# A change to a kernel

A Trainium2 kernel in raw Bass. Each change is traced through the code before it is run; then its result is given, and at the end why.

## The inputs

From the reference program:

~~~python
D_MODEL = 1024
BATCH = 1
SEQ = 512
DEPTH = 1
DEC_BATCH = 8
DEC_SEQ = 8
PAST_LEN = 2048
PAGE_SIZE = 128
M_HEADS = 4
M_HEAD_DIM = 128
M_WIDTH = M_HEADS * M_HEAD_DIM
M_CHUNK = 64
CONV_WIDTH = 4
QK_WIDTH = 2 * M_WIDTH
A_HEADS = 4
A_HEAD_DIM = 128
A_GROUP_WIDTH = A_HEADS * A_HEAD_DIM
WINDOWS = (128, 512, 2048)
DILATIONS = (1, 4, 16)
N_GROUPS = 3
A_OUT_WIDTH = A_GROUP_WIDTH
IN_SPLITS = (QK_WIDTH, M_WIDTH, M_WIDTH, M_HEADS, M_HEADS) + (A_GROUP_WIDTH,) * (3 * N_GROUPS) + (D_MODEL, D_MODEL)
D_IN = sum(IN_SPLITS)
P_HEADS = 8
P_QDIM = 256
P_HALF = P_QDIM // 2
P_NKEYS = 128
P_EXPERTS = P_NKEYS * P_NKEYS
P_TOPK = 16
P_TOKEN_BLOCK = 256
RMS_EPS = 1e-6
kernel_name = 'hybrid_mlstm_dilated_attn_peer_step'
~~~

The reference program's inputs, by name, type and shape:

~~~text
x_prompt: float32 [1, 512, 1024]
x_sample: float32 [8, 8, 1024]
cache_win0_kv: float32 [1, 8, 128, 2, 4, 128]
cache_win1_kv: float32 [1, 8, 512, 2, 4, 128]
cache_win2_kv: float32 [1, 8, 2048, 2, 4, 128]
state_mlstm_C: float32 [1, 8, 4, 128, 128]
state_mlstm_n: float32 [1, 8, 4, 128]
state_mlstm_m: float32 [1, 8, 4]
state_conv: float32 [1, 8, 3, 1024]
c_prompt: float32 [1, 1024]
c_sample: float32 [8, 1024]
w_ada: float32 [1, 1024, 6144]
b_ada: float32 [1, 6144]
g_pre1: float32 [1, 1024]
g_post1: float32 [1, 1024]
g_pre2: float32 [1, 1024]
g_post2: float32 [1, 1024]
w_in: float32 [1, 1024, 8712]
conv_w: float32 [1, 4, 1024]
conv_b: float32 [1, 1024]
b_igate: float32 [1, 4]
b_fgate: float32 [1, 4]
mh_norm_g: float32 [1, 512]
w_a: float32 [1, 512, 1024]
w_b: float32 [1, 512, 1024]
w_out: float32 [1, 1024, 1024]
peer_wq: float32 [1, 1024, 2048]
peer_k1: float32 [1, 128, 128]
peer_k2: float32 [1, 128, 128]
peer_u: float32 [1, 16384, 1024]
peer_v: float32 [1, 16384, 1024]
~~~

## The kernel

This version passes the check below. Parts that the changes do not touch are left out, as marked.

~~~python
from contextlib import ExitStack
import numpy as np
import concourse.bass as bass
from concourse import mybir
F32 = mybir.dt.float32
U32 = mybir.dt.uint32
ALU = mybir.AluOpType
ACT = mybir.ActivationFunctionType
AX = mybir.AxisListType.X
P = 128
D = 1024
KD = D // P
SEQ = 512
PT = SEQ // P
NS, LS = 8, 8
TS = NS * LS
T = SEQ + TS
TH = T // 2
H = 4
G = 3
WINDOWS = (128, 512, 2048)
DILATIONS = (1, 4, 16)
RES = (1, 4, 8)
CW = 4
PH = 8
TOPK = 16
NKEYS = 128
SLOTS = PH * TOPK
# ... lines 29 to 31 left out
NC = NS + 1
CHUNK = 512
NR = 3
NCH = PT + 1
# ... lines 36 to 45 left out
NKMAX = max(sum(n for _, _, n, _ in key_cols(i)) for i in range(PT))
# ... lines 47 to 57 left out
        at = row % LS
# ... lines 59 to 86 left out
def broadcast_mid(ap, n, at):
    dims = [list(x) for x in ap.ap]
# ... lines 89 to 94 stand in the diff
        w, n = WINDOWS[g], max(1, WINDOWS[g] // 256)
        size = (w - LS) * D // n
        for s in range(NS):
            for c in range(n):
                at = c * size
# ... lines 100 to 103 left out
    def __init__(self, eng, sem):
        self.eng, self.sem, self.n = eng, sem, 0
# ... lines 106 to 109 left out
def modulated_input(nc, k, d, n, held):
    ORDER = (0, 2, 1, 3)
    HALF = KD // 2
    x = n.x
    with ExitStack() as ctx:
        sb = lambda n, s, dt=F32: ctx.enter_context(nc.sbuf_tensor(n, s, dt))
# ... lines 116 to 124 left out
        ready = [k.sem(f"ada_w_ready{r}") for r in range(len(ORDER))]
        s_c, s_pad, s_silu, s_mm, s_part, s_fold, s_mod, s_chain, s_ident, s_const, s_x, s_sq, s_ms, s_rt, s_xn, s_tr, s_ev, s_in, s_shift = (
            k.sem("ada_" + name) for name in ("c", "pad", "silu", "mm", "part", "fold", "mod", "chain", "ident", "const", "x",
                                              "sq", "ms", "rt", "xn", "turned", "taken", "input", "shift"))
        ps = k.ps
        SAMPLE, FOLD, TURN = 2, 3, 4
        with nc.Block() as block:
            @block.sync
            def _(sp):
                sp.dma_start(cT[:], d["cT"]).then_inc(s_c, 16)
                sp.dma_start(x[:, 0:PT, :], d["x_prompt"].rearrange("(t p) n -> p t n", p=P)).then_inc(s_x, 16)
                sp.dma_start(x[0:TS, PT, :], d["x_sample"]).then_inc(s_x, 16)
                for at, chunk in enumerate(ORDER):
                    sp.dma_start(w[:, at], d["w_ada"][chunk]).then_inc(ready[at], 16)
                for r in range(held.slots):
                    sp.dma_start(held.w[:, r], d["w_attn_qk"][r]).then_inc(held.ready[r], 16)
                held.loaded = held.slots
# ... lines 142 to 210 left out
                def take(at):
                    dve.wait_ge(s_mm, at + 1)
                    dve.tensor_copy(part[:, at, :], ps[:, at % 2, :]).then_inc(s_part, 1)
# ... lines 214 to 258 left out
class LateModulation:
    CHUNKS = 4 * D // CHUNK
    FIRST = 2 * D // CHUNK
    SLOTS = 1
    BANK = 7
    def __init__(self, nc, k, d, ctx):
        sb = lambda n, s: ctx.enter_context(nc.sbuf_tensor(n, s, F32, side="right"))
        self.k, self.d = k, d
        self.ring = sb("late_ring", [P, self.SLOTS, KD, CHUNK])
        self.bias, self.gain = sb("late_bias", [P, D]), sb("late_gain", [P, D])
        self.rows = sb("late_rows", [P, D])
        self.ready = [k.sem(f"late_w_ready{r}") for r in range(self.SLOTS)]
        self.s_mm, self.s_in, self.s_taken, self.s_rows, self.s_out = (
            k.sem("late_" + n) for n in ("mm", "in", "taken", "rows", "out"))
    def load(self, sp, chunks):
        for w in chunks:
            if w >= self.SLOTS:
                sp.wait_ge(self.s_mm, w - self.SLOTS + 1)
            sp.dma_start(self.ring[:, w % self.SLOTS], self.d["w_ada"][self.FIRST + w]).then_inc(
                self.ready[w % self.SLOTS], 16)
# ... lines 279 to 281 left out
    def product(self, pe, w):
        pe.wait_ge(self.ready[w % self.SLOTS], 16 * (w // self.SLOTS + 1))
        if w >= 4:
            pe.wait_ge(self.s_taken, w // 4)
        for c in range(KD):
            for j in range(4):
                mm = pe.matmul(self.k.ps[32 * j:32 * j + 32, self.BANK, (w % 4) * P:(w % 4 + 1) * P], self.k.cs[:, c, :],
                               self.ring[:, w % self.SLOTS, c, j * P:(j + 1) * P], start=c == 0, stop=c == KD - 1)
        mm.then_inc(self.s_mm, 1)
    def take(self, dve, half):
        o, mid = half * CHUNK, half * CHUNK + CHUNK // 2
        rows, gain = self.rows, self.gain
# ... lines 294 to 310 left out
def weight_ring(nc, k, name, ctx, slots, side=None):
    ring = Shared()
    ring.w = ctx.enter_context(nc.sbuf_tensor(name + "_ring", [P, slots, KD, CHUNK], F32, side=side))
    ring.ready = [k.sem(f"{name}_w_ready{r}") for r in range(slots)]
    ring.slots, ring.loaded = slots, 0
    return ring
def project(nc, k, name, rhsT, jobs, early=None, late=None, masks=None):
    units = []
    for n, (kind, _, _) in enumerate(jobs):
        units += [(n, j) for j in range(CHUNK // P if kind == "feature" else NCH)]
    last_unit = {}
    for u, (n, _) in enumerate(units):
# ... lines 323 to 325 left out
        wring, ready, slots = held.w, held.ready, held.slots
        s_mm, s_ev = k.sem(name + "_mm"), k.sem(name + "_taken")
        ps = k.ps
        with nc.Block() as block:
            @block.gpsimd
            def _(pool):
                for u in range(len(units)):
                    if k.rolls:
                        pool.wait_ge(s_mm, u + 1)
                        dst, src = k.rolls.pop()
                        pool.dma_start(dst, src).then_inc(k.s_roll, 16)
# ... lines 337 to 373 left out
            def _(dve):
                if late:
                    late.take(dve, 0)
                    late.take(dve, 1)
# ... lines 378 to 388 left out
    jobs = []
    for n in range(2 * G):
        def take(act, j, halves, n=n):
            act.activation(a.qk[:, H * n + j, 0:TH], halves[0], ACT.Copy)
            act.activation(a.qk[:, H * n + j, TH:SEQ], halves[1][:, 0:SEQ - TH], ACT.Copy)
            return act.activation(k.qkS[:, H * n + j, :], halves[1][:, SEQ - TH:], ACT.Copy)
        jobs.append(("feature", d["w_attn_qk"][n], take))
    for g in range(G):
        def take(act, j, r, res, g=g):
            return act.activation(a.v[:, j, g, :] if j < PT else k.vS[:, g, :], res, ACT.Copy)
# ... lines 399 to 401 left out
    def __init__(self, nc, k, d, ctx):
        self.d = d
        self.tile = ctx.enter_context(nc.sbuf_tensor("pa_masks", [P, G, SEQ], F32))
        self.loaded = k.sem("pa_masks")
    def load(self, sp):
        sp.dma_start(self.tile[:], self.d["c_masks"]).then_inc(self.loaded, 16)
    def of(self, g, n):
        return self.tile[:, g, SEQ - n:]
class MlstmProjections:
    SLOTS = 2
    BANK = 6
    WIDE = CHUNK // 2
    def __init__(self, nc, k, d, m, ctx):
        self.k, self.m = k, m
        self.ring = ctx.enter_context(nc.sbuf_tensor("mp_ring", [P, self.SLOTS, KD, self.WIDE], F32))
        self.ready = [k.sem(f"mp_w_ready{r}") for r in range(self.SLOTS)]
        self.s_mm, self.s_taken = k.sem("mp_mm"), k.sem("mp_taken")
# ... lines 419 to 421 left out
        for load in range(self.loads):
# ... lines 423 to 425 left out
    def load(self, sp):
        for n in range(self.loads):
            if n >= self.SLOTS:
                sp.wait_ge(self.s_mm, self.last[n - self.SLOTS])
            sp.dma_start(self.ring[:, n % self.SLOTS], self.weights[n]).then_inc(self.ready[n % self.SLOTS], 16)
# ... lines 431 to 447 left out
    def take(self, act, count):
        m = self.m
        for u in range(self.done_act, self.done_act + count):
# ... lines 451 to 465 left out
            ins.then_inc(self.s_taken, 1)
        self.done_act += count
def prompt_attention(nc, k, d, a, m):
    steps = [(i, h) for i in range(PT) for h in range(H)]
# ... lines 470 to 477 stand in the diff
        rden = sb("pa_rden", [P, N])
        s_s, s_max, s_exp, s_norm, s_t, s_te, s_pv, s_o, s_chain, s_kv = (
            k.sem("pa_" + n) for n in ("scores", "max", "exp", "norm", "turned", "turned_taken", "pv",
                                       "out", "chain", "kv"))
        ps = k.ps
        flat = ps[:, 3:6, :].rearrange("p b n -> p (b n)")
# ... lines 484 to 488 left out
            def _(sp):
                mp.load(sp)
                for g in range(G):
                    sp.dma_start(d["kT_p"][g], a.qk[:, (2 * g + 1) * H:(2 * g + 2) * H, :]).then_inc(s_kv, 16)
                    sp.dma_start(d["v_p"][g], a.v[:, :, g, :]).then_inc(s_kv, 16)
                sp.wait_ge(s_kv, 16 * 2 * G)
            @block.gpsimd
            def _(pool):
                for s in range(N):
                    pool.wait_ge(s_t, s + 1)
                    for _ in range(min(3 if s else 4, len(k.rolls))):
                        dst, src = k.rolls.pop()
                        pool.dma_start(dst, src).then_inc(k.s_roll, 16)
# ... lines 502 to 576 left out
class SampleAttention:
    UNITS = ([(0, 0)] + [(1, r) for r in range(RES[1])], [(2, r) for r in range(4)], [(2, r) for r in range(4, RES[2])])
    PARTS = len(UNITS)
# ... lines 580 to 582 left out
    SR = 3
    QUADS = 2
    AQ = NS // QUADS
    QT = AQ * LS
    OLD, NEW = G * P, G * TS
    SCORES, NEWS = 5, 7
    TURNED, OUT = 5, 7
    def __init__(self, nc, k, d, ctx):
        self.k, self.d = k, d
        sb = lambda n, s: ctx.enter_context(nc.sbuf_tensor(n, s, F32))
        self.ring = sb("sa_ring", [P, self.SR, len(self.UNITS[0]) * H * P])
        self.spread = sb("sa_spread", [P, self.NZ, (self.NW + 1) * self.QT])
        self.sc = sb("sa_sc", [P, self.QUADS, self.OLD + self.NEW])
        self.pN = sb("sa_pN", [TS, self.QUADS * G, P])
        self.oN = self.sc[:, 0, 0:self.QUADS * P].rearrange("p (q n) -> p q n", q=self.QUADS)
        self.mx, self.nb, self.den, self.rden = (sb("sa_" + n, [P, self.QUADS]) for n in ("mx", "nb", "den", "rden"))
        self.ready = [k.sem(f"sa_ready{r}") for r in range(self.SR)]
        self.arrived = [0] * self.SR
        (self.s_zero, self.s_mask, self.s_used, self.s_spread, self.s_news, self.s_nb, self.s_exp, self.s_norm, self.s_turned,
         self.s_taken, self.s_chain, self.s_out) = (
            k.sem("sa_" + n) for n in ("zero", "mask", "used", "spread", "news", "max", "exp", "norm", "turned", "taken",
                                       "chain", "out"))
        self.jobs = [(v, s, part) for v in range(2) for s in range(NS) for part in range(self.PARTS)]
    def load(self, sp, jobs):
        d, ring = self.d, self.ring
# ... lines 608 to 625 left out
    def places(self, n, g):
        QT = self.QT
# ... lines 628 to 631 left out
    def turned(self, q, g):
        n = q * G + g
        return self.k.ps[:, self.TURNED + n // 4, (n % 4) * P:(n % 4 + 1) * P]
# ... lines 635 to 637 left out
    def lay(self, dve, n):
# ... lines 639 to 641 left out
        if n >= self.NZ:
            dve.wait_ge(self.s_used, self.PARTS * (n - self.NZ + 1))
        if n == NS:
            dve.wait_ge(self.s_taken, 1)
        for g in range(G):
            if n < NS:
                src = self.k.qkS[:, 2 * g * H:(2 * g + 1) * H, s * LS:(s + 1) * LS]
            else:
                src = self.turned(s // self.AQ, g).rearrange("p (h n) -> p h n", h=H)[:, :, a * LS:(a + 1) * LS]
            ins = dve.tensor_copy(self.places(n, g), src.rearrange("p h (j r) -> p r h j", r=RES[g]))
        ins.then_inc(self.s_spread, 1)
    def zeros(self, pe, bank, first, n):
        for h in range(H):
# ... lines 655 to 670 left out
        ps, QT = self.k.ps, self.QT
# ... lines 672 to 691 left out
        ps, sc, OLD, NEW = self.k.ps, self.sc, self.OLD, self.NEW
# ... lines 693 to 712 left out
    def turn(self, pe):
        OLD, sc, ident = self.OLD, self.sc, self.k.ident
        pe.wait_ge(self.s_norm, 1)
        for q in range(self.QUADS):
            for g in range(G):
                pe.transpose(self.turned(q, g), sc[:, q, g * P:(g + 1) * P], ident[:])
                mm = pe.transpose(self.turned_new(q, g), sc[:, q, OLD + g * TS:OLD + (g + 1) * TS], ident[:])
        mm.then_inc(self.s_turned, 1)
    def take_new(self, act):
        ps, pN = self.k.ps, self.pN
        act.wait_ge(self.s_turned, 1)
        act.activation(pN[:, 0:2, :].rearrange("p a n -> p (a n)"), ps[0:TS, self.TURNED + 1, 2 * P:], ACT.Copy)
        act.activation(pN[:, 2:, :].rearrange("p a n -> p (a n)"), ps[0:TS, self.TURNED + 2, :],
                       ACT.Copy).then_inc(self.s_taken, 1)
    def new_values(self, pe):
        k, QT = self.k, self.QT
        pe.wait_ge(self.s_taken, 1)
        self.zeros(pe, self.OUT, 0, self.QUADS * P)
# ... lines 731 to 736 left out
    def take_sums(self, act):
        act.wait_ge(self.s_used, 2 * NS * self.PARTS)
        act.activation(self.sc[:, 0, 0:self.QUADS * P], self.k.ps[:, self.OUT, 0:self.QUADS * P],
                       ACT.Copy).then_inc(self.s_taken, 1)
    def turn_sums(self, pe):
        pe.wait_ge(self.s_taken, 2)
        for q in range(self.QUADS):
            mm = pe.transpose(self.k.ps[:, self.TURNED, q * P:(q + 1) * P], self.oN[:, q, :], self.k.ident[:])
        mm.then_inc(self.s_turned, 1)
    def take_out(self, act):
        k, QT = self.k, self.QT
        act.wait_ge(self.s_turned, 2)
        for q in range(self.QUADS):
            ins = act.activation(k.oaT[:, :, SEQ + q * QT:SEQ + (q + 1) * QT],
                                 k.ps[:, self.TURNED, q * P:(q + 1) * P].rearrange("p (h n) -> p h n", h=H), ACT.Copy)
        ins.then_inc(self.s_taken, 1)
        act.wait_ge(self.s_taken, 3)
    def store_new(self, sp):
        k, d = self.k, self.d
# ... lines 756 to 761 stand in the diff
def conv_and_gates(nc, k, d, m, sa):
    RAWS = NS * (CW - 1 + LS)
    with ExitStack() as ctx:
        sb = lambda n, s, dt=F32: ctx.enter_context(nc.sbuf_tensor(n, s, dt))
# ... lines 766 to 771 left out
        gb = sb("cg_gb", [H, 2])
# ... lines 773 to 784 stand in the diff
        s_in, s_st, s_gm, s_gt, s_lf, s_f, s_cv, s_silu, s_rows, s_exp, s_tr, s_chain, s_out, s_new, s_mn, s_sc = (
            k.sem("cg_" + n) for n in ("in", "state", "gate_mm", "gate_taken", "logf", "f_abs", "conv", "silu", "rows",
                                       "exp", "turned", "chain", "out", "new", "mnew", "kscale"))
        s_one = k.sem("cg_act")
        ps = k.ps
        def rows(t):
            return t[:, 0:SEQ].rearrange("h (c t) -> h c t", c=PT), t[:, SEQ:T].rearrange("h (s l) -> h s l", s=NS)
        with nc.Block() as block:
# ... lines 793 to 810 left out
            def _(pool):
                sa.zero(pool)
                pool.memset(m.ones[:], 1.0)
                pool.wait_ge(s_silu, 2 * H)
                for b in range(H, 2 * H):
                    ins = pool.tensor_scalar(m.qk[:, b, :], m.qk[:, b, :], SCALE, None, ALU.mult)
                ins.then_inc(s_sc, 1)
                pool.wait_ge(s_sc, 1)
# ... lines 819 to 870 left out
            def _(dve):
# ... lines 872 to 948 left out
                for c in range(NCH):
                    r = tile_rows(c)
# ... lines 951 to 958 stand in the diff
# ... lines 959 to 969 left out
# ... lines 970 to 998 stand in the diff
                pool.memset(n_[:], 0.0).then_inc(s_z, 1)
                pool.memset(qm[:], 0.0).then_inc(s_z, 1)
                pool.wait_ge(s_z, 3)
                for h in range(H):
# ... lines 1003 to 1008 stand in the diff
                pool.wait_ge(s_in, 32)
                pool.wait_ge(s_mid, NCH)
# ... lines 1011 to 1015 left out
            def _(pe):
# ... lines 1017 to 1059 left out
                def turn(c):
                    r = tile_rows(c)
                    pe.wait_ge(s_hn, c + 1)
                    if c >= 1:
                        pe.wait_ge(s_tt, c)
                    for h in range(H):
# ... lines 1066 to 1073 stand in the diff
                                       start=True, stop=True)
                    mm.then_inc(s_su, 1)
                scores(0)
                sa.turn(pe)
# ... lines 1078 to 1091 stand in the diff
                pe.wait_ge(sa.s_taken, 3)
# ... lines 1093 to 1102 stand in the diff
                    r, cols = tile_rows(c), tile_cols(c)
                    act.wait_ge(s_e, c + 1)
                    for h in range(H):
                        ins = act.activation(w[0:r, h, 0:r], w[0:r, h, 0:r], ACT.Exp, bias=m.cols[0:r, c, A_, h:h + 1])
# ... lines 1107 to 1112 stand in the diff
                    for h in range(H):
# ... lines 1114 to 1121 stand in the diff
                    act.wait_ge(m.s_const, 48)
                    for h in range(H):
# ... lines 1124 to 1129 stand in the diff
                sa.normalised(dve, chain)
                dve.wait_ge(m.s_const, 48)
                for c in range(NCH):
# ... lines 1133 to 1143 left out
                    if c == 0:
                        sa.lay(dve, NS)
# ... lines 1146 to 1151 stand in the diff
                    chain.step(dve.scalar_tensor_tensor(dn[0:r], dn[0:r], -1.0, dn[0:r], ALU.mult, ALU.max))
                    chain.step(dve.tensor_tensor(dn[0:r], dn[0:r], m.cols[0:r, c, E_, :], ALU.max))
# ... lines 1154 to 1170 left out
                    for h in range(H):
                        ins = dve.tensor_tensor_reduce(iw[0:r, h, :], hn[0:r, h, :], hn[0:r, h, :], 1.0, 0.0, ALU.mult,
# ... lines 1173 to 1178 stand in the diff
                    if 1 <= c < LAST:
# ... lines 1180 to 1185 left out
                for h in range(H):
                    dve.wait_ge(s_su, h + 2)
                    for half in range(2):
                        dst = C0[:, 4 * half:4 * half + 4, h, :]
# ... lines 1190 to 1270 stand in the diff
BLOCKS = ([(i, h) for h in range(PH) for i in range(GROUP)] + [(i, h) for h in range(PH) for i in range(GROUP, PT)]
# ... lines 1272 to 1274 left out
QUERY_BANK, SCORE_BANK, SUM_BANK, SIDE_BANK = 0, 1, 2, 6
# ... lines 1276 to 1290 left out
def load_query_weights(sp, d, e, r):
    sp.dma_start(e.wq[:], d["peer_wq"][r % PH]).then_inc(e.wq_ready, 16)
# ... lines 1293 to 1301 left out
RING = 10
BATCH = 2
# ... lines 1304 to 1307 left out
WIDE = RING + 2
# ... lines 1309 to 1315 left out
def output_and_experts(nc, k, d, e, front):
    with ExitStack() as ctx:
        sb = lambda n, s, dt=F32: ctx.enter_context(nc.sbuf_tensor(n, s, dt))
        ring, gate2, fy = e.ring, e.gf[:, 0:2], e.gf[:, 2]
# ... lines 1320 to 1323 left out
        s_mm, s_sq, s_ms, s_rt, s_y1, s_x1, s_h2, s_tr, s_tt = (
            k.sem("op_" + n) for n in ("mm", "square", "ms", "root", "taken", "x1", "h2", "turned", "turned_taken"))
# ... lines 1326 to 1332 left out
        crest = sb("pr_crest", [P, TOPK, TOPK])
        top = sb("pr_top", [P, TOPK])
# ... lines 1335 to 1341 stand in the diff
        exs = sb("pr_exs", [P, 1])
        rex = sb("pr_rex", [P, 1])
        idx = sb("pr_idx", [P, 4, TOPK], U32)
        wgt = sb("pr_wgt", [P, 4, TOPK])
# ... lines 1346 to 1352 stand in the diff
        frs = sb("pr_frs", [P, 1])
        arrived = [k.sem(f"pr_row{r}") for r in range(WIDE)]
        s_keys, s_in, s_q, s_qt, s_sc, s_sct, s_nt, s_ex, s_idx, s_dot, s_gel, s_dg, s_v, s_cf, s_fsq, s_fms, s_frt, s_ft, s_y, s_out, s_chain, s_act = (
            k.sem("pr_" + n) for n in ("keys", "in", "query", "query_taken", "scores", "scores_taken", "top", "exp",
                                       "routed", "dots", "gelu", "diag", "values", "coef", "sum_square", "sum_ms",
                                       "sum_root", "sum_taken", "y", "out", "chain", "act"))
        s_gate, s_sig, s_branch, s_taken, s_add, s_out_mm, s_yT = (
            k.sem("side_" + n) for n in ("gate", "sigmoid", "branch", "taken", "add", "mm", "taken_rows"))
        side_sig = front.sig
        ps = k.ps
# ... lines 1363 to 1366 left out
        def query_of(i, f):
            if i == PT:
                return e.later[f]
            return e.first[:, f % 4, i % GROUP * P:(i % GROUP + 1) * P]
# ... lines 1371 to 1376 stand in the diff
                for u in range(SIDE_EARLY):
                    sp.wait_ge(s_branch, u + 1)
                    sp.dma_start(front.unit[:, u], d["w_merge"][u + 2]).then_inc(front.unit_ready[u], 16)
# ... lines 1380 to 1441 left out
            def _(pe):
# ... lines 1443 to 1465 left out
                def product(i):
                    for n in range(2):
                        if i == 0:
                            pe.wait_ge(front.s_w[n], 16)
                        for c in range(KD):
                            mm = pe.matmul(ps[:, 2 * i + n, :], front.merged[:, c, tile_cols(i)], front.w[:, n, c, :],
                                           start=c == 0, stop=c == KD - 1)
                    mm.then_inc(s_mm, 1)
                def turn(i):
                    r, bank = tile_rows(i), 4 + 2 * i if i < GROUP else SIDE_BANK
                    pe.wait_ge(s_h2, i + 1)
                    for c in range(KD):
                        mm = pe.transpose(ps[:, bank + c // 4, (c % 4) * P:(c % 4) * P + r],
# ... lines 1479 to 1485 stand in the diff
                        mm = pe.matmul(ps[:, SIDE_BANK, 0:REST], front.unit[:, u % 2, c, :], k.hT[:, c, rest_cols],
                                       start=c == 0, stop=c == KD - 1)
                    mm.then_inc(s_gate, 1)
                def rest_branch(u):
                    if u >= 1:
                        pe.wait_ge(s_taken, u)
                    src = k.oaT if u % 2 else k.hmT
                    for c in range(H):
                        mm = pe.matmul(ps[:, SIDE_BANK + 1, 0:REST], front.unit[:, u % 2, KD + c, :], src[:, c, rest_cols],
# ... lines 1495 to 1501 stand in the diff
                    if f >= 2:
# ... lines 1503 to 1630 left out
                def turned(i):
                    r, bank = tile_rows(i), 4 + 2 * i if i < GROUP else SIDE_BANK
                    act.wait_ge(s_tr, i + 1)
                    src = ps[:, bank:bank + 2, :].rearrange("p b (c t) -> p (b c) t", t=P)
                    act.activation(e.h2T[:, :, tile_cols(i)], src[:, :, 0:r], ACT.Copy).then_inc(s_tt, 1)
# ... lines 1636 to 1850 left out
def build(nc, d):
    with ExitStack() as ctx:
        sb = lambda n, s, dt=F32, c=ctx: c.enter_context(nc.sbuf_tensor(n, s, dt))
# ... lines 1854 to 1859 left out
        k.sem = early_sem
        k.ps = ctx.enter_context(nc.psum_tensor("ps", [P, 8, 512], F32))
        k.ident = sb("ident", [P, P])
        k.sel = sb("sel", [H, H * P])
        k.block = sb("block", [TS, NS])
# ... lines 1865 to 1871 left out
        k.hT, k.oaT, k.hmT = trunk[:, 0:KD, :], trunk[:, KD:KD + H, :], trunk[:, KD + H:, :]
        ml, raws = ExitStack(), ExitStack()
        with ExitStack() as att, ExitStack() as beside:
# ... lines 1875 to 1882 left out
            with ExitStack() as pa:
                a = Shared()
                a.qk = sb("a_qk", [P, 2 * G * H, SEQ], F32, pa)
                a.v = sb("a_v", [P, PT, G, H * P], F32, pa)
                a.masks = Masks(nc, k, d, pa)
# ... lines 1888 to 1893 stand in the diff
                rs = lambda n, s: raws.enter_context(nc.sbuf_tensor(n, s, F32, side="right"))
                m.raw, m.rawS = rs("m_raw", [P, 2 * H, CW - 1 + SEQ]), rs("m_rawS", [P, 2 * H, NS * (CW - 1 + LS)])
                prompt_attention(nc, k, d, a, m)
# ... lines 1897 to 1937 stand in the diff
    from concourse.bass_utils import run_bass_kernel_spmd
    a = {n: np.asarray(x) for n, x in inputs.items()}
    W = H * P
    w_in = a["w_in"][0]
    at = np.cumsum([0, 2 * W, W, W, H, H] + [W] * (3 * G) + [D, D]).tolist()
# ... lines 1943 to 1994 left out
    d["rows"] = nc.dram_tensor("rows", (NC, 4, D), F32, kind="Internal").ap()
# ... lines 1996 to 2002 left out
        keep = min(WINDOWS[g], SEQ)
# ... lines 2004 to 2014 left out
~~~

## The check

Each version is built for the chip and then run in the instruction-level simulator with its race detector on. The run must end, and the outputs must be finite and agree with the reference within bounds. A version can fail by a data race, a semaphore race, a deadlock, NaN or inf, wrong values, a read of memory that it has not written, or a refusal by the build. The simulator fills memory that was never written with NaN and refuses most reads of bytes that still belong to an earlier tile.

## Change 1, to the kernel above

~~~diff
--- before.py
+++ after.py
@@ -89,6 +89,10 @@
     return bass.AP(ap.tensor, ap.offset, dims[:at] + [[0, n]] + dims[at:])
 class Shared:
     pass
+def aligned(offset):
+    return -(-offset // 32) * 32
+def placed(nc, name, shape, offset):
+    return nc.alloc_sbuf_tensor_at(name, shape, F32, offset=offset)
 def roll_pieces(d):
     out = []
     for g in range(G):
@@ -470,8 +474,8 @@
     N = len(steps)
     with ExitStack() as ctx:
         sb = lambda n, s, dt=F32: ctx.enter_context(nc.sbuf_tensor(n, s, dt))
-        prob = sb("pa_prob", [P, 2, NKMAX])
-        probT = sb("pa_probT", [P, 2, NKMAX])
+        prob = placed(nc, "pa_prob", [P, 2, NKMAX], k.keep)
+        probT = placed(nc, "pa_probT", [P, 2, NKMAX], k.keep + 8 * NKMAX)
         mx = sb("pa_mx", [P, N, 4])
         nb = sb("pa_nb", [P, N])
         den = sb("pa_den", [P, N])
@@ -756,6 +760,7 @@
         for g in range(G):
             sp.dma_start(d["kT_s"][g], k.qkS[:, (2 * g + 1) * H:(2 * g + 2) * H, :]).then_inc(self.s_out, 16)
         sp.dma_start(d["v_s"], k.vS[0:TS]).then_inc(self.s_out, 16)
+    def stored(self, sp):
         sp.wait_ge(self.s_out, 16 * (G + 1))
 A_, W_, E_, X_ = range(4)
 CG_LOADS = (NS + 1) * SampleAttention.PARTS
@@ -773,12 +778,8 @@
         m0 = sb("cg_m0", [H, NS])
         carry = sb("cg_carry", [H, T])
         restart = sb("cg_restart", [H, T])
-        ig = sb("cg_ig", [H, T])
-        fg = sb("cg_fg", [H, T])
-        lf = sb("cg_lf", [H, T])
-        e = sb("cg_e", [H, T])
-        bb = sb("cg_b", [H, T])
-        mt = sb("cg_mt", [H, T])
+        ig, fg, lf, e, bb, mt = (placed(nc, "cg_" + n, [H, T], k.keep + 4 * T * j)
+                                 for j, n in enumerate(("ig", "fg", "lf", "e", "b", "mt")))
         mprev = sb("cg_mprev", [H, PT + NS])
         mlast = sb("cg_mlast", [H, PT + NS])
         mnew = sb("cg_mnew", [H, 1 + NS])
@@ -951,8 +952,58 @@
                     dve.tensor_copy(m.cols[0:r, c], ps[0:r, 4, c * 16:(c + 1) * 16].rearrange("p (k h) -> p k h", k=4))
                 chain.step(dve.tensor_copy(m.dcols[:], ps[:, 0, 0:H * (PT + NS)].rearrange("p (h n) -> p h n", h=H)))
                 sa.masked(dve, chain, smask)
-def mlstm(nc, k, d, m, sa):
+class Merge:
+    UNITS = 2 * KD
+    ORDER = tuple(range(1, 2 * KD, 2)) + tuple(range(0, 2 * KD, 2))
+    GATE, BRANCH = 6, 7
+    HALF = slice(CHUNK // 2, CHUNK)
+    def __init__(self, nc, k, d, o, ctx):
+        self.k, self.d, self.o = k, d, o
+        self.sig = ctx.enter_context(nc.sbuf_tensor("mg_sig", [P, 2, GROUPED], F32))
+        self.s_gate, self.s_branch, self.s_sig, self.s_taken, self.s_add = (
+            k.sem("mg_" + n) for n in ("gate", "branch", "sigmoid", "taken", "add"))
+    def load(self, sp, t):
+        if t >= 2:
+            sp.wait_ge(self.s_branch, t - 1)
+        u = self.ORDER[t] if t < self.UNITS else t - self.UNITS
+        sp.dma_start(self.o.unit[:, t % 2], self.d["w_merge"][u]).then_inc(self.o.unit_ready[t % 2], 16)
+    def product(self, pe, t):
+        k, unit = self.k, self.o.unit[:, t % 2]
+        pe.wait_ge(self.o.unit_ready[t % 2], 16 * (t // 2 + 1))
+        if t >= 1:
+            pe.wait_ge(self.s_sig, t)
+        for c in range(KD):
+            mm = pe.matmul(k.ps[:, self.GATE, self.HALF], unit[:, c, :], k.hT[:, c, 0:GROUPED], start=c == 0,
+                           stop=c == KD - 1)
+        mm.then_inc(self.s_gate, 1)
+        if t >= 1:
+            pe.wait_ge(self.s_taken, t)
+        src = k.oaT if self.ORDER[t] % 2 else k.hmT
+        for c in range(H):
+            mm = pe.matmul(k.ps[:, self.BRANCH, self.HALF], unit[:, KD + c, :], src[:, c, 0:GROUPED], start=c == 0,
+                           stop=c == H - 1)
+        mm.then_inc(self.s_branch, 1)
+    def sigmoid(self, act, t):
+        act.wait_ge(self.s_gate, t + 1)
+        if 2 <= t < KD + 2:
+            act.wait_ge(self.s_taken, t - 1)
+        if t >= KD + 2:
+            act.wait_ge(self.s_add, t - KD - 1)
+        act.activation(self.sig[:, t % 2, :], self.k.ps[:, self.GATE, self.HALF], ACT.Sigmoid).then_inc(self.s_sig, 1)
+    def take(self, dve, t):
+        b, sig, merged = t % KD, self.sig[:, t % 2, :], self.o.merged
+        dve.wait_ge(self.s_sig, t + 1)
+        dve.wait_ge(self.s_branch, t + 1)
+        dst = merged[:, b, :] if t < KD else sig
+        dve.tensor_tensor(dst, self.k.ps[:, self.BRANCH, self.HALF], sig, ALU.mult).then_inc(self.s_taken, 1)
+        if t >= KD:
+            dve.wait_ge(self.s_taken, t + 1)
+            dve.tensor_tensor(merged[:, b, :], merged[:, b, :], sig, ALU.add).then_inc(self.s_add, 1)
+def mlstm_and_merge(nc, k, d, m, sa, o):
     LAST = NCH - 1
+    before_sums = lambda c: 2 * c - 1
+    after_sums = lambda c: 2 * c
+    TAIL = 2 * LAST + 1
     with ExitStack() as ctx:
         sb = lambda n, s, dt=F32: ctx.enter_context(nc.sbuf_tensor(n, s, dt))
         C = sb("ml_C", [P, H, P])
@@ -970,29 +1021,50 @@
         ss = sb("ml_ss", [P, H])
         ms = sb("ml_ms", [P, H])
         rt = sb("ml_rt", [P, H])
-        qm = sb("ml_qm", [P, H, NS * (TS + LS)])
-        vm = sb("ml_vm", [TS, H, NS, P])
+        qm = placed(nc, "ml_qm", [P, H, NS * (TS + LS)], m.at_rows)
+        vm = placed(nc, "ml_vm", [TS, H, NS, P], m.at_qk)
+        mg = Merge(nc, k, d, o, ctx)
         s_in, s_pre, s_e, s_w, s_s, s_mid, s_iw, s_h1, s_ms, s_rt, s_hn, s_tr, s_tt, s_c, s_vm, s_su, s_sc, s_dec, s_z, s_qm, s_out, s_chain = (
             k.sem("ml_" + n) for n in ("in", "pre", "expo", "w", "s", "mid", "inter", "sum", "ms", "root", "h", "turned",
                                        "turned_taken", "state", "vmask", "seq_update", "seq_state", "decayed", "zero",
                                        "qmask", "out", "chain"))
         ps = k.ps
-        UPDATE = ((1, 2), (3, 6), (7, 5), (1, 2))
+        UPDATE = ((1, 2), (3, 5), (1, 2), (3, 5))
         by_head = lambda bank, r: ps[0:r, bank, :].rearrange("p (h t) -> p h t", h=H)
         with nc.Block() as block:
             @block.sync
             def _(sp):
                 sp.dma_start(C0[:], d["C0"]).then_inc(s_in, 16)
                 sp.dma_start(n0[:], d["n0"]).then_inc(s_in, 16)
-                sa.load(sp, range(CG_LOADS, len(sa.jobs)))
+                def cache(n):
+                    sa.load(sp, range(n * sa.PARTS, (n + 1) * sa.PARTS))
+                mg.load(sp, 0)
+                mg.load(sp, 1)
+                cache(NS + 1)
+                mg.load(sp, 2)
+                for c in range(1, NCH):
+                    mg.load(sp, before_sums(c) + 2)
+                    if NS + 2 * c < 2 * NS:
+                        cache(NS + 2 * c)
+                    mg.load(sp, after_sums(c) + 2)
+                    if NS + 2 * c + 1 < 2 * NS:
+                        cache(NS + 2 * c + 1)
+                sp.wait_ge(sa.s_used, 2 * NS * sa.PARTS)
+                for n in range(2):
+                    sp.dma_start(o.w[:, n], d["w_out"][n]).then_inc(o.s_w[n], 16)
                 sp.wait_ge(s_c, PT)
                 sp.dma_start(d["C_p"], C[:]).then_inc(s_out, 16)
                 sp.dma_start(d["n_p"], n_[:]).then_inc(s_out, 16)
                 sa.store_new(sp)
+                for t in range(TAIL, mg.UNITS - 2):
+                    mg.load(sp, t + 2)
                 sp.wait_ge(s_sc, 1 + H)
                 sp.dma_start(d["C_s"], C0[:]).then_inc(s_out, 16)
                 sp.dma_start(d["n_s"], n0[:]).then_inc(s_out, 16)
+                for t in range(mg.UNITS, mg.UNITS + 2):
+                    mg.load(sp, t)
                 sp.wait_ge(s_out, 64)
+                sa.stored(sp)
             @block.gpsimd
             def _(pool):
                 pool.memset(C[:], 0.0).then_inc(s_z, 1)
@@ -1003,6 +1075,8 @@
                     out = qm[:, h, :].rearrange("p (s r) -> p s r", r=TS + LS)[:, :, 0:LS]
                     ins = pool.tensor_copy(out, m.qk[:, h, SEQ:T].rearrange("p (s l) -> p s l", s=NS))
                 ins.then_inc(s_qm, 1)
+                pool.wait_ge(s_qm, 1)
+                pool.wait_ge(s_pre, NCH)
                 for h in range(H):
                     pool.tensor_tensor(vm[:, h], broadcast_mid(m.v[0:TS, LAST, h * P:(h + 1) * P], NS, 1),
                                        broadcast_mid(k.block[:], P, 2), ALU.mult).then_inc(s_vm, 1)
@@ -1066,8 +1140,8 @@
                         mm = pe.transpose(ps[:, 4, h * P:h * P + r], hn[0:r, h, :], k.ident[0:r, 0:r])
                     mm.then_inc(s_tr, 1)
                 def update(h):
-                    if h == H - 1:
-                        pe.wait_ge(s_sc, 2)
+                    if h >= 2:
+                        pe.wait_ge(s_sc, h)
                     vh = vm[:, h].rearrange("p s n -> p (s n)")
                     for half in range(2):
                         mm = pe.matmul(ps[:, UPDATE[h][half], :], kw[0:TS, h, :], vh[:, half * CHUNK:(half + 1) * CHUNK],
@@ -1078,14 +1152,20 @@
                 sums(0)
                 sa.new_values(pe)
                 sa.product(pe, NS)
+                mg.product(pe, 0)
                 for c in range(1, NCH):
                     scores(c)
                     turn(c - 1)
+                    if c == LAST:
+                        pe.wait_ge(s_tt, GROUP)
+                    mg.product(pe, before_sums(c))
                     sa.product(pe, NS + 2 * c - 1)
                     sums(c)
+                    mg.product(pe, after_sums(c))
                     if c < LAST:
                         sa.product(pe, NS + 2 * c)
                 sa.turn_sums(pe)
+                mg.product(pe, TAIL)
                 pe.wait_ge(s_h1, NCH)
                 pe.wait_ge(s_iw, NCH)
                 pe.wait_ge(s_vm, H)
@@ -1093,10 +1173,13 @@
                 for h in range(H):
                     mm = pe.matmul(ps[:, 0, h * NS:(h + 1) * NS], kw[0:TS, h, :], k.block[:], start=True, stop=True)
                 mm.then_inc(s_su, 1)
-                for h in range(H - 1):
+                for h in range(H):
                     update(h)
-                turn(LAST)
-                update(H - 1)
+                    if h == 0:
+                        turn(LAST)
+                    mg.product(pe, TAIL + 1 + h)
+                for t in range(TAIL + 1 + H, mg.UNITS):
+                    mg.product(pe, t)
             @block.scalar
             def _(act):
                 for c in range(NCH):
@@ -1107,6 +1190,8 @@
                     ins.then_inc(s_w, 1)
                     if c == 0:
                         sa.take_new(act)
+                    else:
+                        mg.sigmoid(act, before_sums(c))
                     if c == LAST:
                         sa.take_sums(act)
                     act.wait_ge(s_mid, c + 1)
@@ -1114,8 +1199,10 @@
                         ins = act.activation(iw[0:r, h, :], by_head(2, r)[:, h, :], ACT.Copy,
                                              scale=m.cols[0:r, c, W_, h:h + 1])
                     ins.then_inc(s_iw, 1)
+                    mg.sigmoid(act, after_sums(c))
                     if c == LAST:
                         sa.take_out(act)
+                        mg.sigmoid(act, TAIL)
                     act.wait_ge(s_ms, c + 1)
                     act.activation(rt[0:r], ms[0:r], ACT.Sqrt).then_inc(s_rt, 1)
                     act.wait_ge(s_tr, c + 1)
@@ -1124,6 +1211,8 @@
                         ins = act.activation(k.hmT[:, h, cols], ps[:, 4, h * P:h * P + r], ACT.Copy,
                                              scale=mhg[:, h:h + 1])
                     ins.then_inc(s_tt, 1)
+                for t in range(TAIL + 1, mg.UNITS):
+                    mg.sigmoid(act, t)
             @block.vector
             def _(dve):
                 chain = Chain(dve, s_chain)
@@ -1146,6 +1235,8 @@
                         sa.lay(dve, NS + 1)
                     elif c < LAST:
                         sa.lay(dve, NS + 2 * c)
+                    if c >= 1:
+                        mg.take(dve, before_sums(c))
                     dve.wait_ge(s_mid, c + 1)
                     chain.step(dve.tensor_tensor(dn[0:r], ps[0:r, 0, H:2 * H], m.cols[0:r, c, W_, :], ALU.mult))
                     chain.step(dve.tensor_tensor(dn[0:r], ps[0:r, 0, 0:H], dn[0:r], ALU.add))
@@ -1173,6 +1264,9 @@
                                                        ALU.add, ss[0:r, h:h + 1])
                     chain.step(ins)
                     dve.tensor_scalar(ms[0:r], ss[0:r], 1.0 / P, EPS, ALU.mult, ALU.add).then_inc(s_ms, 1)
+                    mg.take(dve, after_sums(c))
+                    if c == LAST:
+                        mg.take(dve, TAIL)
                     dve.wait_ge(s_rt, c + 1)
                     chain.step(dve.reciprocal(rd[0:r], rt[0:r]))
                     dve.tensor_tensor(hn[0:r], hn[0:r], broadcast_mid(rd[0:r], P, 2), ALU.mult).then_inc(s_hn, 1)
@@ -1190,81 +1284,9 @@
                         ins = dve.tensor_tensor(dst, dst, ps[:, UPDATE[h][half], :].rearrange("p (s n) -> p s n", n=P),
                                                 ALU.add)
                     ins.then_inc(s_sc, 1)
-def merge(nc, k, d, e, o):
-    AHEAD, UNITS = 3, 2 * KD
-    with ExitStack() as ctx:
-        sb = lambda n, s: ctx.enter_context(nc.sbuf_tensor(n, s, F32, side="right"))
-        unit = (KD + H) * P
-        ring = e.h2[:].rearrange("p t n -> p (t n)")[:, 0:AHEAD * unit].rearrange("p (a c n) -> p a c n", a=AHEAD, n=P)
-        sig = sb("mg_sig", [P, 2, GROUPED])
-        ready = [k.sem(f"mg_ready{r}") for r in range(AHEAD)]
-        s_gate, s_branch, s_sig, s_taken, s_add = (k.sem("mg_" + n) for n in ("gate", "branch", "sigmoid", "taken", "add"))
-        ps = k.ps
-        cols = slice(0, GROUPED)
-        with nc.Block() as block:
-            @block.sync
-            def _(sp):
-                for u in range(UNITS):
-                    if u >= AHEAD:
-                        sp.wait_ge(s_branch, u - AHEAD + 1)
-                    sp.dma_start(ring[:, u % AHEAD], d["w_merge"][u]).then_inc(ready[u % AHEAD], 16)
-                    if u in (8, 10):
-                        n = (u - 8) // 2
-                        sp.dma_start(o.w[:, n], d["w_out"][n]).then_inc(o.s_w[n], 16)
-                    if u == 12:
-                        sp.dma_start(e.x1[:, 0:GROUP, :], d["x_prompt"][0:GROUPED].rearrange("(t p) n -> p t n", p=P)
-                                     ).then_inc(o.s_x, 16)
-                    if u == 13:
-                        for j in range(3):
-                            sp.dma_start(o.rows_p[:, j, :], d["rows"][0, (0, 2, 1)[j]].partition_broadcast(P)).then_inc(o.s_r, 16)
-                    if u == 14:
-                        load_query_weights(sp, d, e, 0)
-                for u in range(2):
-                    sp.dma_start(o.unit[:, u], d["w_merge"][u]).then_inc(o.unit_ready[u], 16)
-            @block.tensor
-            def _(pe):
-                def gate(u):
-                    pe.wait_ge(ready[u % AHEAD], 16 * (u // AHEAD + 1))
-                    if u >= 2:
-                        pe.wait_ge(s_sig, u - 1)
-                    for c in range(KD):
-                        mm = pe.matmul(ps[:, 2 * (u % 2), 0:GROUPED], ring[:, u % AHEAD, c, :], k.hT[:, c, cols],
-                                       start=c == 0, stop=c == KD - 1)
-                    mm.then_inc(s_gate, 1)
-                def branch(u):
-                    if u >= 2:
-                        pe.wait_ge(s_taken, u - 1)
-                    src = k.oaT if u % 2 else k.hmT
-                    for c in range(H):
-                        mm = pe.matmul(ps[:, 2 * (u % 2) + 1, 0:GROUPED], ring[:, u % AHEAD, KD + c, :], src[:, c, cols],
-                                       start=c == 0, stop=c == H - 1)
-                    mm.then_inc(s_branch, 1)
-                gate(0)
-                for u in range(UNITS):
-                    if u + 1 < UNITS:
-                        gate(u + 1)
-                    branch(u)
-            @block.scalar
-            def _(act):
-                for u in range(UNITS):
-                    act.wait_ge(s_gate, u + 1)
-                    if u >= 2 and u % 2 == 0:
-                        act.wait_ge(s_taken, u - 1)
-                    if u >= 3 and u % 2 == 1:
-                        act.wait_ge(s_add, u // 2)
-                    act.activation(sig[:, u % 2, :], ps[:, 2 * (u % 2), 0:GROUPED], ACT.Sigmoid).then_inc(s_sig, 1)
-            @block.vector
-            def _(dve):
-                for u in range(UNITS):
-                    b = u // 2
-                    dst = sig[:, 1] if u % 2 else o.merged[:, b, :]
-                    dve.wait_ge(s_sig, u + 1)
-                    dve.wait_ge(s_branch, u + 1)
-                    dve.tensor_tensor(dst, ps[:, 2 * (u % 2) + 1, 0:GROUPED], sig[:, u % 2, :], ALU.mult).then_inc(s_taken, 1)
-                    if u % 2:
-                        dve.wait_ge(s_taken, u + 1)
-                        dve.tensor_tensor(o.merged[:, b, :], o.merged[:, b, :], sig[:, 1], ALU.add).then_inc(s_add, 1)
-                dve.wait_ge(s_add, KD)
+                    mg.take(dve, TAIL + 1 + h)
+                for t in range(TAIL + 1 + H, mg.UNITS):
+                    mg.take(dve, t)
 GROUP = 2
 GROUPED = GROUP * P
 REST = T - GROUPED
@@ -1335,7 +1357,7 @@
         pos = sb("pr_pos", [P, TOPK], U32)
         part = sb("pr_part", [P, 2, TOPK], U32)
         partf = sb("pr_partf", [P, 2, TOPK])
-        hot = sb("pr_hot", [P, 2, TOPK, TOPK])
+        hot = placed(nc, "pr_hot", [P, 2, TOPK, TOPK], k.keep + 4 * WIDE * P)
         pick = sb("pr_pick", [P, 2, TOPK])
         ntop = sb("pr_ntop", [P, 1])
         ex = sb("pr_ex", [P, TOPK])
@@ -1346,7 +1368,7 @@
         dots = sb("pr_dots", [P, WIDE])
         gel = sb("pr_gel", [P, WIDE])
         coef = sb("pr_coef", [P, WIDE])
-        diag = sb("pr_diag", [P, WIDE, P])
+        diag = placed(nc, "pr_diag", [P, WIDE, P], k.keep)
         fss = sb("pr_fss", [P, 2])
         fms = sb("pr_fms", [P, 1])
         frt = sb("pr_frt", [P, 1])
@@ -1371,6 +1393,12 @@
         with nc.Block() as block:
             @block.sync
             def _(sp):
+                sp.dma_start(e.x1[:, 0:GROUP, :], d["x_prompt"][0:GROUPED].rearrange("(t p) n -> p t n", p=P)).then_inc(
+                    front.s_x, 16)
+                for j in range(3):
+                    sp.dma_start(front.rows_p[:, j, :], d["rows"][0, (0, 2, 1)[j]].partition_broadcast(P)).then_inc(
+                        front.s_r, 16)
+                load_query_weights(sp, d, e, 0)
                 sp.dma_start(keysT[:], d["keysT"]).then_inc(s_keys, 16)
                 sp.wait_ge(s_q, query_count(1, 0))
                 load_query_weights(sp, d, e, 1)
@@ -1479,7 +1507,7 @@
                                           e.h2[0:r, i, c * P:(c + 1) * P], k.ident[0:r, 0:r])
                     mm.then_inc(s_tr, 1)
                 def rest_gate(u):
-                    pe.wait_ge(front.unit_ready[u % 2], 16 * (u // 2 + 1))
+                    pe.wait_ge(front.unit_ready[u % 2], 16 * (KD + u // 2 + 1))
                     if u >= 1:
                         pe.wait_ge(s_sig, u)
                     for c in range(KD):
@@ -1495,7 +1523,7 @@
                                        start=c == 0, stop=c == H - 1)
                     mm.then_inc(s_branch, 1)
                 def rest_product(f):
-                    pe.wait_ge(front.unit_ready[f % 2], 16 * (KD + f // 2 + 1))
+                    pe.wait_ge(front.unit_ready[f % 2], 16 * (2 * KD + f // 2 + 1))
                     if f == 0:
                         pe.wait_ge(s_add, KD)
                         pe.wait_ge(s_sig, 2 * KD)
@@ -1888,6 +1916,10 @@
                 late = LateModulation(nc, k, d, beside)
                 attention_projections(nc, k, d, a, held, late)
                 beside.close()
+                o = Shared()
+                o.unit = ctx.enter_context(nc.sbuf_tensor("side_unit", [P, 2, KD + H, P], F32, side="right"))
+                o.merged = ctx.enter_context(nc.sbuf_tensor("merged", [P, KD, GROUPED], F32, side="right"))
+                k.keep = nc.sbuf_top
                 ms = lambda n, s: ml.enter_context(nc.sbuf_tensor(n, s, F32, side="right"))
                 m = Shared()
                 m.v, m.o = ms("m_v", [P, NCH, H * P]), ms("m_o", [P, NCH, H * P])
@@ -1897,41 +1929,39 @@
             nc.clear_and_free_semaphores(k.early)
             nc.all_engine_barrier()
             k.sem = lambda n: ctx.enter_context(nc.semaphore(n))
+            at_ring = aligned(nc.sbuf_base)
             sa = SampleAttention(nc, k, d, att)
+            o.w = placed(nc, "op_w", [P, 2, KD, CHUNK], at_ring)
+            o.s_w = [k.sem(f"op_w{n}") for n in range(2)]
+            o.unit_ready = [k.sem(f"side_unit_ready{u}") for u in range(2)]
             ls = lambda n, s: att.enter_context(nc.sbuf_tensor(n, s, F32))
+            m.at_qk = aligned(nc.sbuf_base)
             m.qk = ls("m_qk", [P, 2 * H, T])
+            m.at_rows = aligned(nc.sbuf_base)
             m.rows, m.M, m.decay = ls("m_rows", [H, 4, T]), ls("m_M", [H, T]), ls("m_decay", [H, PT + NS])
             m.cols, m.dcols, m.ones = ls("m_cols", [P, NCH, 4, H]), ls("m_dcols", [P, H, PT + NS]), ls("m_ones", [P, 1])
             m.tri, m.stri, m.mhg = ls("m_tri", [P, P]), ls("m_stri", [P, TS]), ls("m_mhg", [P, H])
             m.s_const = k.sem("m_const")
             conv_and_gates(nc, k, d, m, sa)
             raws.close()
-            mlstm(nc, k, d, m, sa)
+            mlstm_and_merge(nc, k, d, m, sa, o)
             ml.close()
         e = Shared()
+        e.ring = sb("pr_ring", [P, RING, 2 * D])
         e.x1, e.h2, e.h2T = sb("x1", [P, NCH, D]), sb("h2", [P, NCH, D]), trunk[:, KD:, :]
         e.wq = sb("pr_wq", [P, KD, 2 * P])
         e.wq_ready = k.sem("pr_wq_ready")
         e.first = trunk[:, 0:4, 0:GROUPED]
         e.later = [trunk[:, 4 + f // 4, f % 4 * TS:(f % 4 + 1) * TS] for f in range(2 * PH)]
-        e.ring, e.gf = sb("pr_ring", [P, RING, 2 * D]), sb("pr_gf", [P, 3, D])
+        e.gf = sb("pr_gf", [P, 3, D])
         e.wide = trunk[:, KD:, :].rearrange("p c t -> p (c t)")[:, 0:2 * 2 * D].rearrange("p (r n) -> p r n", r=2)
-        o = Shared()
-        flat = e.ring[:].rearrange("p r n -> p (r n)")
-        at = 2 * KD * CHUNK
-        o.w = flat[:, 0:at].rearrange("p (n c x) -> p n c x", n=2, c=KD)
-        o.merged = flat[:, at:at + KD * GROUPED].rearrange("p (c t) -> p c t", c=KD)
         o.rows_p = e.gf
-        o.unit = sb("side_unit", [P, 2, KD + H, P])
         o.rows_s = o.unit[:].rearrange("p a c n -> p (a c n)").rearrange("p (j n) -> p j n", j=3)
         spare = e.h2[:, GROUP:NCH, :].rearrange("p t n -> p (t n)")
         o.rest = spare[:, 0:KD * REST].rearrange("p (c t) -> p c t", c=KD)
         o.sig = [e.x1[:, GROUP, u * REST:(u + 1) * REST] for u in range(2)]
         o.s_xr = [k.sem(f"op_x{i}") for i in range(GROUP, NCH)]
-        o.unit_ready = [k.sem(f"side_unit_ready{u}") for u in range(2)]
-        o.s_w = [k.sem(f"op_w{n}") for n in range(2)]
         o.s_r, o.s_x, o.s_rs = k.sem("op_rows"), k.sem("op_x"), k.sem("op_sample_rows")
-        merge(nc, k, d, e, o)
         output_and_experts(nc, k, d, e, o)
 def kernel(**inputs):
     import concourse.bacc as bacc
~~~

### Trace

1. Hunks in order.
- `aligned`, `placed`: SBUF tensors at a fixed offset.
- `prob`, `probT` placed at `k.keep`.
- `store_new` loses its wait to a new `stored`.
- `ig`…`mt` placed at `k.keep`.
- New `Merge`: ring `o.unit` (2 slots), upper halves of banks 6 and 7, `sig`, five semaphores.
- `qm` over `m.rows`, `vm` over `m.qk`; `UPDATE` banks (1,2),(3,5).
- Sync queue: merge loads, cache loads, `o.w` over the `sa` ring.
- Pool: waits `s_qm`, `s_pre` before `vm`.
- PE, ACT, DVE: `product`, `sigmoid`, `take` interleaved; `merge` removed.
- `hot`, `diag` placed at `k.keep`; x, rows and wq loads moved; `unit_ready` targets raised by 16·KD.
- `build`: `o.unit`, `o.merged` on the right side, `k.keep = nc.sbuf_top`, `e.ring` allocated first.

2. Where is `k.keep`? It is read after `o.unit` and `o.merged` are allocated on the right. If the top moves down, it is the low end of `merged`, and the placed tensors lie in `merged` (8·256·4 = 8192 B) and `unit` (2·12·128·4 = 12288 B): 20480 B.
- `ig`…`mt`: 6·4·576 = 13824 B, dead before the mLSTM block.
- `prob`+`probT`: 16·NKMAX. `key_cols` is left out, so this total cannot be formed.
- `diag`: 12·128·4 = 6144 B, `hot`: 2048 B. The sum is 8192 B, exactly `merged`, clear of `unit`.
Are `diag` and `hot` written while `product(i)` still reads `front.merged`? `hot` belongs to routing and `diag` is written only after it; routing needs queries from `h2T`, made by `turn(i)` after `s_h2`. The writers' lines are left out; the printed dataflow puts them after `product(0)` on PE, and that they also follow `product(1)` rests on PE's call order, which is left out.

3. Order of units. LAST = 4, TAIL = 9. PE issues t = 0, then (1,2), (3,4), (5,6), (7,8), then 9, 10–13 beside `update`, then 14, 15. ACT: c=0 gives 0; c≥1 gives 2c−1 and 2c; then 9; then 10–15. DVE takes in the same order. `ORDER[0..7]` is odd and reads `oaT[:, :, 0:256]`, written in prompt attention. `ORDER[8..]` is even and reads `hmT[:, :, 0:256]`; t = 8 follows `pe.wait_ge(s_tt, GROUP)` at c = 4, covering tiles 0 and 1. Block b = t % 8: t = 0 is unit 1, t = 8 is unit 0, the same pair as before. The sum commutes.

4. Ring counts. `load(t)` waits `s_branch ≥ t−1`, so `product(t−2)` has finished with the slot. Slot 0 gets t = 0, 2, …, 14 (128), then t = 16 (144). `rest_gate(0)` waits 16·(8+0+1) = 144, which matches. Loads 16 and 17 fetch `w_merge[0]`, `[1]`. Sync issues 0–2, 3–10 in the loop, 11–15 from `range(9, 14)`, then 16, 17. `cache` covers 9, 10–15, starting at job `CG_LOADS`.

5. `sig` reuse. `sigmoid(t)` overwrites slot t%2: for t = 2…9 it waits `s_taken ≥ t−1`; for t = 10 it waits `s_add ≥ 1`, the add of t = 8. The add at t = 8 reads `merged[:, 0]` from t = 0 under `s_taken ≥ 9`. Gate and branch halves are guarded by `s_sig ≥ t` and `s_taken ≥ t`. These hold.

6. Bank 6 against `sa`. `turned(q, g)` has n = 0…5: n = 4, 5 occupy bank 6 columns 0:256, and `take_new` reads bank 6 columns 256: and all of bank 7 on ACT. `product(0)` follows `new_values`, which waits `sa.s_taken ≥ 1`, so the upper halves are free. The lower half of bank 6 is still live: `lay(n)` for n ≥ 8 reads `turned(s // AQ, g)` on DVE, and for sequences 4–7 (q = 1, g = 1, 2) that is bank 6. The lays are spread out: `lay(NS + 2c)` gives n = 10, 12, 14 at c = 1, 2, 3.

7. Is `lay(12)` ordered against the gate write into bank 6? On DVE at c = 2 the order is `lay(12)`, then `mg.take(dve, 3)`. On PE at c = 2 the order is `scores(2)`, `turn(1)`, `mg.product(pe, 3)`, `sa.product(11)`. The gate of `product(3)` waits only `unit_ready` and `s_sig ≥ 3`. `lay(12)` waits `s_used ≥ PARTS·(12−NZ+1)`. With NZ = 2 that is `sa.product(10)`, issued at c = 1; with NZ = 1 it is `sa.product(11)`, after `product(3)`, and then `product(4)` (gate waits `s_sig ≥ 4`) is at issue. `scores(2)` and `turn(1)` wait on lines partly left out; `s_hn ≥ 2` comes from DVE at c = 1, before `lay(12)`. The printed waits give no order in either direction between this DVE read and the PE gate write. The Trainium skill's page "PSUM — Partial Sum Buffer" states that two engines on one bank and quadrant collide even at disjoint columns. The read covers all 128 partitions.

8. Bank 7. `sa.OUT` accumulates in columns 0:256 from `zeros` through the last `sa.product`. The branch matmul has `start=c == 0` on bank 7, 128 partitions. The same page states that a start clears the written-bits of the whole bank, so the next accumulating matmul overwrites. PE order: `new_values`, `sa.product(8)`, `product(0)`, `product(1)`, `sa.product(9)`. The flags in `zeros` and `sa.product` are left out. If the sequences use disjoint columns but rely on the `new_values` seed, the seed for sequences 1–7 is lost after `product(0)`: wrong sample-attention values. Per sequence, three parts are issued together.

9. Bank 7 across engines. `take(0)` on DVE reads bank 7 upper half after `s_branch ≥ 1`. PE then runs `product(1)`, whose branch waits `s_taken ≥ 1`, and only afterwards `sa.product(9)`. That instance is ordered. `take(1)` waits `s_branch ≥ 2`; PE goes directly from `product(1)` to `sa.product(9)`, writing bank 7 lower half. Its printed dependency is `lay(9)`'s `s_spread`, issued at c = 0, before `take(1)`. So the DVE read of bank 7 and the PE write to bank 7 start from the same point, unordered. This is the earliest collision, at c = 1.

10. Remaining places.
- `vm` is 16384 B inside `m.qk` (18432 B), on partitions 0–63. It is guarded by `s_qm` and `s_pre ≥ 5`; whether `s_pre` covers PE's last reads of `m.qk` is in lines left out.
- `qm` is 9216 B, equal to `m.rows`; its memset has no printed wait, and reads of `m.rows` in this block are not printed.
- `o.w` is 32768 B over a ring of 3·5·512·4 = 30720 B, spilling 2048 B into `spread`, after `s_used ≥ 48`. It lies in the first 32 KiB of `e.ring` if the bases agree.
- `update(2)` waits `s_sc ≥ 2`, which frees banks 1, 2.
- New operands: `take` has one PSUM input; the transfers are fp32 to fp32.

11. Weighing. The counts close. The first fault met is step 9: `take(1)` reads bank 7 while `sa.product(9)` writes it, with no wait between them. Step 7 repeats the pattern on bank 6. The cleared written-bits of step 8 would show only at the end as wrong values. The forecast is a data race by PSUM bank conflict, with wrong values second.

Verdict before the run: it fails with a data race (chance of passing: 17 in 100).

### Result

The version failed with a data race.

~~~text
PsumBankConflict: PSUM bank conflict (core 0): DVE READ(ps) and the earlier PE WRITE(ps) both use PSUM bank 7, partitions 0-31, and nothing orders them: the earlier instruction is PE instruction #2085 and engine DVE is only synchronized with PE instructions through #2072.
Prior Instruction I-3792 :  PE Matmult out=[dt.float32@ps_set+3584:[[4096, 32], [1, 128]]] in=[dt.float32@sa_ring_set+1536:[[7680, 128], [1, 128]], dt.float32@sa_spread_set+2096:[[3392, 128], [1, 32]]] start_tensor_calc=False stop_tensor_calc=False tile_size=(128, 32) tile_position=(0, 0) 
Current Instruction I-4845 : DVE TensorTensor wait:S[mg_branch]>=2 out=[dt.float32@merged_set+256:[[2048, 128], [1, 256]]] in=[dt.float32@ps_set+3840:[[4096, 128], [1, 256]], dt.float32@mg_sig_set+256:[[512, 128], [1, 256]]] op=AluOpType.mult  update:S[mg_taken]++1
~~~

## Trying a fix

Step 9: the DVE read waiting `mg_branch` >= 2 is `take(1)`, bank 7 upper half; PE #2085, fed by `sa_ring` without start, is `sa.product(9)`. Steps 7 and 8 matter too: this repair gives `OUT` bank 7 alone, and it must also remove `lay`'s reads from bank 6.

~~~diff
--- before.py
+++ after.py
@@ -652,5 +652,7 @@
                 src = self.k.qkS[:, 2 * g * H:(2 * g + 1) * H, s * LS:(s + 1) * LS]
             else:
-                src = self.turned(s // self.AQ, g).rearrange("p (h n) -> p h n", h=H)[:, :, a * LS:(a + 1) * LS]
+                quad = s // self.AQ
+                held = self.sc[:, 1, (g - 1) * P:g * P] if quad and g else self.turned(quad, g)
+                src = held.rearrange("p (h n) -> p h n", h=H)[:, :, a * LS:(a + 1) * LS]
             ins = dve.tensor_copy(self.places(n, g), src.rearrange("p h (j r) -> p r h j", r=RES[g]))
         ins.then_inc(self.s_spread, 1)
@@ -726,4 +728,5 @@
         ps, pN = self.k.ps, self.pN
         act.wait_ge(self.s_turned, 1)
+        act.activation(self.sc[:, 1, 0:2 * P], ps[:, self.TURNED + 1, 0:2 * P], ACT.Copy)
         act.activation(pN[:, 0:2, :].rearrange("p a n -> p (a n)"), ps[0:TS, self.TURNED + 1, 2 * P:], ACT.Copy)
         act.activation(pN[:, 2:, :].rearrange("p a n -> p (a n)"), ps[0:TS, self.TURNED + 2, :],
@@ -956,5 +959,5 @@
     UNITS = 2 * KD
     ORDER = tuple(range(1, 2 * KD, 2)) + tuple(range(0, 2 * KD, 2))
-    GATE, BRANCH = 6, 7
+    GATE, BRANCH = 6, 6
     HALF = slice(CHUNK // 2, CHUNK)
     def __init__(self, nc, k, d, o, ctx):
@@ -972,11 +975,10 @@
         pe.wait_ge(self.o.unit_ready[t % 2], 16 * (t // 2 + 1))
         if t >= 1:
-            pe.wait_ge(self.s_sig, t)
+            pe.wait_ge(self.s_taken, t)
         for c in range(KD):
             mm = pe.matmul(k.ps[:, self.GATE, self.HALF], unit[:, c, :], k.hT[:, c, 0:GROUPED], start=c == 0,
                            stop=c == KD - 1)
         mm.then_inc(self.s_gate, 1)
-        if t >= 1:
-            pe.wait_ge(self.s_taken, t)
+        pe.wait_ge(self.s_sig, t + 1)
         src = k.oaT if self.ORDER[t] % 2 else k.hmT
         for c in range(H):
~~~

Gate, sigmoid, branch and take now alternate on bank 6, so neither engines nor starts meet there. Bank 7 keeps the attention sums alone. Tiles 4 and 5 move into `sc[:, 1]`, dead after `turn`, before `s_taken` reaches 1. Each sigmoid that PE awaits follows work already issued, so no cycle shows. The placed `qm`, `vm`, `diag` and `hot` rest on left-out lines and may hide a second fault. Chance of passing: 66 in 100.

The patched version passed the check.

The run confirms that the check passes, in the simulator and not on a chip. The patch cures the fault and keeps the merge in this block. Putting both halves in bank 6 gives up the overlap of a unit's branch with its sigmoid, and of the next gate with `take`. "remove `lay`'s reads from bank 6" is no must: waits could order them. That no cycle shows rested partly on left-out lines.

## Why change 1 failed

The rule comes from the message and the Trainium skill's page "PSUM — Partial Sum Buffer": two engines on one bank and quadrant collide even at disjoint columns. On a chip, should the two overlap, the page reports an error status and wrong data for the reader. Before the change nothing had to order this pair: `merge` used banks 0 to 3, not bank 7, and ran in a block of its own, after the sample attention's sums were done.

The trace in hindsight. The deciding step was 9, and it holds. It took the waits inside `sa.product` from left-out lines; the message confirms that nothing orders the pair. Step 7 left `NZ` open and step 8 lacked the matmul flags. No run showed either fault alone, and the patched version has neither: `lay` reads the bank 6 tiles from `sc`, and the merge no longer starts groups in bank 7. The patched version leaves the `placed` tensors of steps 2 and 10, which also rested on left-out lines, as they are, and it passes in the simulator.

To carry over. When a change packs a new matmul result into the free columns of a PSUM bank already in use, list the accesses to that bank during the same span and find the waits that order each pair from two engines that share a 32-partition quadrant, the new result's readers against the old matmuls too; disjoint columns do not separate them.
